# A change to a kernel

A Trainium2 kernel in Tile. Each change is traced through the code before it is run; then its result is given, and at the end why.

## The inputs

From the reference program:

~~~python
D_MODEL = 1024
BATCH = 1
SEQ = 1024
DEPTH = 2
GRID_W = 64
CTX_LEN = 256
MIX_WIDTH = D_MODEL
F_GROUPS = 4
F_CH = MIX_WIDTH // 2 // F_GROUPS
F_WIDTH = F_GROUPS * F_CH
H_DIFF = 4
DH = MIX_WIDTH // 2 // H_DIFF // 2
DV = 2 * DH
QK_WIDTH = H_DIFF * 2 * DH
ATT_WIDTH = H_DIFF * DV
F0 = 0
Q0 = F0 + F_WIDTH
K0 = Q0 + QK_WIDTH
V0 = K0 + QK_WIDTH
G0 = V0 + ATT_WIDTH
EVEN_IN = G0 + MIX_WIDTH
CONV_WIDTH = MIX_WIDTH
CONV_K = 3
ODD_IN = 4 * CONV_WIDTH
N_EVEN = (DEPTH + 1) // 2
N_ODD = DEPTH // 2
ROPE_BASE = 10000.0
Q_BLOCK = 128
EPS = 1e-6
ATTN_SCALE = DH ** -0.5
kernel_name = "hybrid_fourier_diffattn_shortconv_dit"
_drawn_inputs = setup_inputs
def setup_inputs(seed: int = 0) -> dict:
    key = jax.random.key(seed)
    ks = jax.random.split(key, 20)
    f32 = jnp.float32
    D = D_MODEL
    nrm = lambda k, shape, s: (jax.random.normal(k, shape, f32) * s)
    return {
        "x": nrm(ks[0], (BATCH, SEQ, D), 1.0),
        "c": nrm(ks[1], (BATCH, D), 1.0),
        "ctx": nrm(ks[2], (BATCH, CTX_LEN, D), 1.0),
        "c_ctx": nrm(ks[3], (D,), 1.0),
        "norm_g": 1.0 + nrm(ks[4], (DEPTH, D), 0.02),
        "ada_w": nrm(ks[5], (DEPTH, D, 3 * D), D ** -0.5),
        "ada_b": nrm(ks[6], (DEPTH, 3 * D), 0.01),
        "even_w_in": nrm(ks[7], (N_EVEN, D, EVEN_IN), D ** -0.5),
        "even_q_norm": 1.0 + nrm(ks[8], (N_EVEN, DH), 0.02),
        "even_k_norm": 1.0 + nrm(ks[9], (N_EVEN, DH), 0.02),
        "even_lambda_q1": nrm(ks[10], (N_EVEN, DH), 0.1),
        "even_lambda_k1": nrm(ks[11], (N_EVEN, DH), 0.1),
        "even_lambda_q2": nrm(ks[12], (N_EVEN, DH), 0.1),
        "even_lambda_k2": nrm(ks[13], (N_EVEN, DH), 0.1),
        "even_subln": 1.0 + nrm(ks[14], (N_EVEN, DV), 0.02),
        "even_w_out": nrm(ks[15], (N_EVEN, MIX_WIDTH, D), MIX_WIDTH ** -0.5),
        "odd_w_in": nrm(ks[16], (N_ODD, D, ODD_IN), D ** -0.5),
        "odd_conv_w": nrm(ks[17], (N_ODD, CONV_K, CONV_WIDTH), CONV_K ** -0.5),
        "odd_w_out": nrm(ks[18], (N_ODD, CONV_WIDTH, D), CONV_WIDTH ** -0.5),
    }
def setup_inputs(seed=0):
    import zlib
    import numpy as np
    out = dict(_drawn_inputs(seed))
    spreads = {}
    factors = {'even_q_norm': 8.0,
     'even_k_norm': 8.0,
     'even_lambda_q1': 8.0,
     'even_lambda_q2': 3.592,
     'even_subln': 7.583}
    for name, (base, spread) in spreads.items():
        noise = np.random.default_rng([zlib.crc32(name.encode()), seed]).standard_normal(out[name].shape)
        drawn = base * np.exp(spread * noise) if base else spread * noise
        out[name] = __import__('jax').numpy.asarray(drawn.astype(out[name].dtype))
    for name, factor in factors.items():
        out[name] = (out[name] * factor).astype(out[name].dtype)
    return out
~~~

## The kernel

This version passes the check below. Parts that the changes do not touch are left out, as marked.

~~~python
from contextlib import ExitStack
import numpy as np
import concourse.bass as bass
import concourse.tile as tile
from concourse import mybir
F32 = mybir.dt.float32
F32R = mybir.dt.float32r
AF = mybir.ActivationFunctionType
ALU = mybir.AluOpType
AX = mybir.AxisListType
PSUM = bass.MemoryType.PSUM
ENG = mybir.EngineType
MANUAL = {ENG.PE, ENG.DVE, ENG.Activation, ENG.Pool}
P = 128
D = 1024
T = 1024
TC = 256
KT = 8
NTC = TC // P
NK = NTC + T // P
NKEY = NK * P
NH = 4
EPS = 1e-6
LAM0 = 0.2
NB = 512
POOLK = 256
S_C, S_G, S_B, S_CW, S_SUB, S_QG, S_KG, S_L = 0, 16, 32, 80, 104, 105, 169, 233
S_N = 489
def block_kernel(tc, A):
# ... lines 30 to 32 left out
    def opn(name, side="left", space=None):
        kw = dict(name=name, bufs=1, side=side, reuse_waits="tile")
        if space is not None:
            kw["space"] = space
        cm = tc.tile_pool(**kw)
        pools[name] = (cm, cm.__enter__())
        return pools[name][1]
    def cls(*names):
        for n in names:
            pools.pop(n)[0].__exit__(None, None, None)
    f32 = lambda t: t.bitcast(F32)
    const = opn("const")
    wp = opn("w")
    hp = opn("h")
    pst = opn("pst", space=PSUM)
    acc = opn("acc", space=PSUM)
    adap = opn("ada", "right")
    hcp = opn("hc", "right")
    small = const.tile([P, S_N], F32, name="small")
    nc.sync.dma_start(out=small, in_=A["small"])
    cst = const.tile([P, 2 + P], F32, name="cst")
    nc.sync.dma_start(out=cst, in_=A["cst"])
    sel, ident = cst[:, 0:2], cst[:, 2:2 + P]
    ones = const.tile([P, P], F32, name="ones")
    nc.vector.memset(ones, 1.0)
    mhalf = const.tile([P, 8], F32, name="mhalf")
    nc.vector.memset(mhalf, -0.5)
    ones_dv = const.tile([P, 1], F32, name="ones_dv")
    nc.vector.memset(ones_dv, 1.0 / P)
    xs = [[None] * KT for _ in range(2)]
    def load_x(half):
        for k in range(KT):
            t = hp.tile([P, NB], F32, name="xt", tag="h", bufs=33)
            nc.sync.dma_start(out=t, in_=A["xT"][k, :, half * NB:(half + 1) * NB])
            xs[half][k] = t
    cs = const.tile([P, KT, 32], F32, name="cs")
# ... lines 69 to 71 left out
    shiftc = [const.tile([P, KT, 2], F32, name=f"shift{L}") for L in range(2)]
    sc = [const.tile([P, KT, 2], F32, name=f"sc{L}") for L in range(2)]
    gate = [const.tile([P, KT], F32, name=f"gate{L}") for L in range(2)]
    bias1 = const.tile([P, 2, KT], F32, name="bias1")
# ... lines 76 to 78 left out
    def ada_load(L, j):
        ts = []
        for q in range(2):
            t = adap.tile([P, 4, NB], F32, name="ada_raw", bufs=3)
            nc.sync.dma_start(out=t, in_=A["ada"][L, j, q])
            ts.append(t)
        return ts
    def ada_mul(L, j, ts=None):
        ts = ts or ada_load(L, j)
        ps = pst.tile([P, NB], F32, name="ps_ada", tag="t", bufs=2)
        for kk in range(2):
            for i in range(4):
                k = 2 * i + kk
                nc.tensor.matmul(ps[32 * i:32 * i + 32, :], lhsT=cs[:, k, :], rhs=ts[k // 4][:, k % 4, :],
                                 start=kk == 0, stop=kk == 1)
        ev = post.tile([P, NB], F32, name="ada_ev", tag="o", bufs=3)
        nc.scalar.copy(out=ev, in_=ps)
        return ev
    def ada_col(L, j, ev):
        ps2 = pst.tile([P, 8], F32, name="ps_col", tag="t", bufs=2)
# ... lines 99 to 119 left out
    wpools = [[wp, 6]]
    wq, W, wsrc = [], [], []
    def wraw():
        if wsrc:
            raw = wp.tile([P, P * KT], F32, name="wraw", bufs=2)
            nc.sync.dma_start(out=raw, in_=wsrc.pop(0))
            wq.append(raw)
    def wnext(n=1, eng=nc.gpsimd):
        for _ in range(n):
            if not wq:
                return
            raw = wq.pop(0)
            pool, nhi = wpools[0]
            wpools.append(wpools.pop(0))
            hi = pool.tile([P, P * KT], F32R, name="whi", bufs=nhi)
            nc.scalar.copy(out=hi, in_=raw)
            lo = pool.tile([P, P * KT], F32R, name="wlo", bufs=nhi)
            eng.tensor_tensor(out=lo, in0=raw, in1=f32(hi), op=ALU.subtract)
            W.append((hi, lo))
            wraw()
    def rms_sum(tiles, n, pool):
        a = pool.tile([P, NB], F32, name="ssq", tag="th", bufs=2)
        for k, t in enumerate(tiles):
            if k == 0:
                nc.scalar.activation(out=a[:, :n], in_=t, func=AF.Square)
            else:
                sq = pool.tile([P, NB], F32, name="sq", tag="o", bufs=3)
                nc.scalar.activation(out=sq[:, :n], in_=t, func=AF.Square)
                nc.vector.tensor_add(out=a[:, :n], in0=a[:, :n], in1=sq[:, :n])
        return token_sums(a, n)
    def token_sums(a, n):
        ps = pst.tile([P, 8], F32, name="ps_ss", tag="t", bufs=2)
        for i in range(n // P):
            nc.tensor.matmul(ps[:, i:i + 1], lhsT=a[:, i * P:(i + 1) * P], rhs=ones[:, 0:1], start=True, stop=True)
        return ps
    def rms_diag(ps, n, pool, tag):
        nt = n // P
        rs = const.tile([P, 4], F32, name="rs", bufs=2)
        nc.vector.tensor_scalar(out=rs[:, :nt], in0=ps[:, :nt], scalar1=1.0 / D, scalar2=EPS,
                                op0=ALU.mult, op1=ALU.add)
        nc.gpsimd.tensor_tensor(out=rs[:, :nt], in0=rs[:, :nt], in1=mhalf[:, :nt], op=ALU.pow)
        dg = pool.tile([P, NB], F32, name="dg", tag=tag[0], bufs=tag[1])
        nc.vector.tensor_tensor(out=dg[:, :n].rearrange("p (t q) -> p t q", t=nt),
                                in0=ident.unsqueeze(1).broadcast_to([P, nt, P]),
                                in1=rs[:, :nt].unsqueeze(2).broadcast_to([P, nt, P]), op=ALU.mult)
        return dg
    def rms_rows(dg, n, pool, tag):
        psr = pst.tile([P, NB], F32, name="ps_r", tag="t", bufs=2)
        nc.tensor.matmul(psr[:, :n], lhsT=ones, rhs=dg[:, :n], start=True, stop=True)
        r = pool.tile([P, NB], F32, name="r", tag=tag[0], bufs=tag[1])
        nc.scalar.copy(out=r[:, :n], in_=psr[:, :n])
        return r
    def modulated(x, n, L, k, col, pool, tag, bufs, eng=nc.vector):
        nc.scalar.activation(out=x, in_=x, func=AF.Identity, scale=sc[L][:, k, col:col + 1],
                             bias=shiftc[L][:, k, col:col + 1])
        hi = pool.tile([P, n], F32R, name="hhi", tag=tag, bufs=bufs)
        nc.scalar.copy(out=hi, in_=x)
        lo = pool.tile([P, n], F32R, name="hlo", tag=tag, bufs=bufs)
        eng.tensor_tensor(out=lo, in0=x, in1=f32(hi), op=ALU.subtract)
        return hi, lo
    post = opn("post", "right")
    lw = post.tile([P, 2, 64], F32, name="lw", tag="sqk", bufs=1)
    l4 = small[:, S_L:S_L + 256].rearrange("p (v d) -> p v d", v=4)
    l2 = const.tile([P, 2], F32, name="l2")
    neglam = const.tile([P, 1], F32, name="neglam")
# ... lines 185 to 189 left out
    g08 = const.tile([P, 1], F32, name="g08")
    nc.vector.tensor_scalar(out=g08, in0=small[:, S_SUB:S_SUB + 1], scalar1=1.0 - LAM0, scalar2=None, op0=ALU.mult)
    gains = post.tile([P, 2, 64], F32, name="gains")
# ... lines 193 to 197 left out
    vd = tc.dram_tile((NH, P, NK, P), F32, name="vd")
    def proj_step(ps, tt, c, k):
        if tt < NTC:
            hh, hl = (a[:, tt * P:(tt + 1) * P] for a in HC[k])
        else:
            half, o = divmod(tt - NTC, 4)
            hh, hl = (a[:, o * P:(o + 1) * P] for a in H[half][k])
        whi, wlo = (w[:, (k % 2) * NB:(k % 2 + 1) * NB] for w in W[(0, 4, 8, 20)[c] + k // 2])
        nc.tensor.matmul(ps, lhsT=hh, rhs=whi, start=k == 0, stop=False)
        nc.tensor.matmul(ps, lhsT=hh, rhs=wlo, start=False, stop=False)
        nc.tensor.matmul(ps, lhsT=hl, rhs=whi, start=False, stop=k == KT - 1)
    def proj_tok(tt, c):
        ps = acc.tile([P, NB], F32, name="ps_tok", tag="acc", bufs=6)
        for k in range(KT):
            proj_step(ps, tt, c, k)
        return ps
    def qk_a(ps, w, tt):
        sq = post.tile([P, NB], F32, name="sqk", bufs=1)
        nc.scalar.activation(out=sq, in_=ps, func=AF.Square)
        s8 = post.tile([P, 8], F32, name="s8", bufs=2)
# ... lines 218 to 220 left out
        kn = post.tile([P, NB], F32, name="kn", bufs=2)
# ... lines 222 to 225 left out
        if not ctx_:
            t = tt - NTC
            t1, t2 = gt[w]
            o = post.tile([P, NB], F32, name="ko", tag="o", bufs=3)
# ... lines 230 to 237 left out
        for b in range(2):
            od = post.tile([P, 4, 2, 64], F32, name="od", bufs=4)
# ... lines 240 to 249 left out
    def qk_b(ods, w, tt):
        for b, od in enumerate(ods):
            pt = pst.tile([P, NB], F32, name="ps_t", tag="t", bufs=2)
            for a in range(4):
                nc.tensor.transpose(pt[:, a * P:(a + 1) * P], od[:, a].rearrange("p r d -> p (r d)"), ident)
            th = post.tile([P, NB], F32R, name="th", tag="th", bufs=2)
# ... lines 256 to 258 left out
            if w == 1:
                tl = post.tile([P, NB], F32R, name="tl", tag="tl", bufs=2)
# ... lines 261 to 266 left out
    man = tc.manual_schedule(engines={ENG.PE})
# ... lines 268 to 270 left out
    HC = [None] * KT
    H = [[None] * KT for _ in range(2)]
    def normed(tiles, n, eng=nc.vector):
        r = rms_rows(rms_diag(rms_sum(tiles, n, post), n, post, ("sqk", 1)), n, post, ("tl", 2))
        for t in tiles:
            eng.tensor_tensor(out=t, in0=t, in1=r[:, :n], op=ALU.mult)
    xc = []
    for k in range(KT):
        t = hcp.tile([P, TC], F32, name="xc", tag="hc", bufs=17)
        nc.sync.dma_start(out=t, in_=A["ctxT"][k])
        xc.append(t)
    rope = wp.tile([P, 2, KT, 64], F32, name="rope", tag="whi", bufs=6)
# ... lines 283 to 291 left out
    accs = [acc.tile([P, NB], F32, name="ps_tok", tag="acc", bufs=6) for _ in first]
    fins = []
    gt = {}
    for w in range(2):
        t1 = post.tile([P, KT, 64], F32, name=f"gt1_{w}")
        nc.gpsimd.tensor_tensor(out=t1, in0=rope[:, 0], in1=gains[:, w:w + 1, :].broadcast_to([P, KT, 64]),
                                op=ALU.mult)
        t2 = post.tile([P, KT, 64], F32, name=f"gt2_{w}")
# ... lines 300 to 307 left out
    def mod0(j):
        for k in (2 * j, 2 * j + 1):
            HC[k] = modulated(xc[k], TC, 0, k, 1, hcp, "hc", 17)
        for k in (2 * j, 2 * j + 1):
            H[0][k] = modulated(xs[0][k], NB, 0, k, 0, hp, "h", 33)
    def steps(j, tiles):
        for i in tiles:
            for k in (2 * j, 2 * j + 1):
                proj_step(accs[i], first[i], 0, k)
# ... lines 317 to 344 left out
    def ada_some():
        if evs:
            ada_col(*evs.pop())
        if adas:
            L, j = adas.pop(0)
            evs.append((L, j, ada_mul(L, j, alds.pop())))
            if adas:
                alds.append(ada_load(*adas[0]))
    wnext(2)
    for i, tt in enumerate(first):
        fins.append(qk_a(accs[i], 1, tt))
    for tt in range(len(first), NK):
# ... lines 357 to 359 left out
    for tt in range(NK):
# ... lines 361 to 364 left out
        ps = proj_tok(tt, 1)
        v = post.tile([P, NB], F32, name="vo", tag="o", bufs=3)
        nc.scalar.copy(out=v, in_=ps)
# ... lines 368 to 372 left out
    for tt in range(NTC, NK):
# ... lines 374 to 382 left out
    def proj_feat(w, rhs, half):
        ps = acc.tile([P, NB], F32, name="ps_feat", tag="acc", bufs=6)
        whi, wlo = w
        for k in range(KT):
            a, b = whi[:, k * P:(k + 1) * P], wlo[:, k * P:(k + 1) * P]
            nc.tensor.matmul(ps, lhsT=a, rhs=rhs[half][k][0], start=k == 0, stop=False)
            nc.tensor.matmul(ps, lhsT=a, rhs=rhs[half][k][1], start=False, stop=False)
            nc.tensor.matmul(ps, lhsT=b, rhs=rhs[half][k][0], start=False, stop=k == KT - 1)
        return ps
    def gate_tile(f, pool, bufs=2):
        w = W[12 + f]
        for half in range(2):
            ps = proj_feat(w, H, half)
            s = pool.tile([P, NB], F32, name="sg_o", tag="o", bufs=bufs)
            nc.scalar.activation(out=s, in_=ps, func=AF.Silu)
            nc.sync.dma_start(out=sgd[f, :, half * NB:(half + 1) * NB], in_=s)
            if fins:
                qk_b(*fins.pop(0))
            if evs:
                ada_some()
# ... lines 403 to 406 left out
    tabs = ftab.tile([P, 4, 4, NB], F32R, name="tabs")
    for i in range(4):
        nc.gpsimd.dma_start(out=tabs[:, i], in_=A["dft"][i])
    ftx = ftab.tile([P, NB + 2], F32R, name="ftx")
    nc.gpsimd.dma_start(out=ftx, in_=A["dftx"])
    zodd, alt = ftx[:, 0:NB], ftx[:, NB:NB + 2]
    cht = ftab.tile([P, 4, P], F32R, name="cht")
# ... lines 414 to 419 left out
    EO = [ftab.tile([P, 4, NB], F32R, name=f"eo{i}") for i in range(4)]
    for n in range(4):
        psa = proj_tok(NTC + n, 3)
        a = ge.tile([P, NB], F32, name="fa", bufs=2)
        nc.scalar.copy(out=a, in_=psa)
        psb = proj_tok(NTC + n + 4, 3)
        for i, op in enumerate((ALU.add, ALU.subtract)):
            e = ge.tile([P, NB], F32, name=f"fe{i}", bufs=1)
            nc.vector.tensor_tensor(out=e, in0=a, in1=psb, op=op)
            nc.scalar.copy(out=EO[2 * i][:, n, :], in_=e)
            nc.vector.tensor_sub(out=EO[2 * i + 1][:, n, :], in0=e, in1=f32(EO[2 * i][:, n, :]))
    cls("h", "w")
    wp = opn("w")
    wpools[:] = [[wp, 2]]
    del W[:]
    wsrc += [A["wo0"][f] for _ in range(2) for f in range(KT)] \
        + [A["wodd"][ct, i] for ct in range(KT) for i in (1, 2, 3, 0)] + [A["wo1"][f] for f in range(KT)]
    wraw()
    wraw()
    ap_ = opn("at")
    fev = opn("fev", "right")
    def split(pool, src, n, name, bufs=1):
        hi = pool.tile([P, n], F32R, name=name + "h", bufs=bufs)
        nc.scalar.copy(out=hi, in_=src)
        lo = pool.tile([P, n], F32R, name=name + "l", bufs=bufs)
        nc.vector.tensor_sub(out=lo, in0=src, in1=f32(hi))
        return hi, lo
    def fft_a(g):
        cs_ = slice(g * P, (g + 1) * P)
        sg = fev.tile([P, T], F32, name="sgf", bufs=1)
        nc.sync.dma_start(out=sg, in_=sgd[g])
        pc = acc.tile([P, NB], F32, name="ps_gc", tag="acc", bufs=6)
        ps = acc.tile([P, NB], F32, name="ps_gs", tag="acc", bufs=6)
        p5 = pst.tile([P, 8], F32, name="ps_g5", tag="t", bufs=2)
        for i, (pp, th, tl) in enumerate(((pc, 0, 1), (ps, 2, 3))):
# ... lines 455 to 465 left out
        ch, cl = split(fev, pc, NB, "gc", 2)
# ... lines 467 to 469 left out
    def fft_b(g, sg, ch, cl, sh, sl, dh, dl):
        pe = acc.tile([P, NB], F32, name="ps_fe", tag="acc", bufs=6)
        po = acc.tile([P, NB], F32, name="ps_fo", tag="acc", bufs=6)
        p6 = pst.tile([P, 8], F32, name="ps_f5", tag="t", bufs=2)
        for pp, a, b, i, n in ((pe, ch, cl, 0, NB), (po, sh, sl, 2, NB), (p6, dh, dl, 0, 2)):
# ... lines 475 to 477 left out
        e = fev.tile([P, NB], F32, name="fee", bufs=1)
        nc.scalar.copy(out=e, in_=pe)
        fo = fev.tile([P, T], F32, name="fo", bufs=2)
# ... lines 481 to 494 left out
    yao = opn("yao", "right")
    pp = opn("pp", "right")
    av = opn("av", "right")
    Yh, Yl = [[None] * KT for _ in range(2)], [[None] * KT for _ in range(2)]
    CH = ((0, 512), (512, 512), (1024, 256))
    S = [sco.tile([P, 3 * NB], F32, name=f"S{m}") for m in range(2)]
    NG = 2 * NH
    NQ = 4 * NG
    preps, tiles, z0s, groups = {}, {}, {}, {}
    def att_prep(h):
        v = ap_.tile([P, NKEY], F32, name="v", bufs=2)
        ks, qs = [], []
        for m in range(2):
            a = 2 * h + m
            qq = ap_.tile([P, T], F32R, name="qq", bufs=4)
            nc.gpsimd.dma_start(out=qq, in_=qd[a].rearrange("p t d -> p (t d)"))
            kk = [ap_.tile([P, NKEY], F32R, name=n, bufs=4) for n in ("kh", "kl")]
            for i in range(2):
                nc.gpsimd.dma_start(out=kk[i], in_=kd[i, a].rearrange("p t d -> p (t d)"))
            ks.append(kk)
            qs.append(qq)
        nc.sync.dma_start(out=v, in_=vd[h].rearrange("p t d -> p (t d)"))
        preps[h] = (ks, qs, v)
    def score(i, m):
        ks, qs, _ = preps[i // 8]
        q = qs[m][:, (i % 8) * P:(i % 8 + 1) * P]
        for c0, cn in CH:
            kc = slice(c0, c0 + cn)
            nc.tensor.matmul(S[m][:, kc], lhsT=q, rhs=ks[m][0][:, kc], start=True, stop=False)
            nc.tensor.matmul(S[m][:, kc], lhsT=q, rhs=ks[m][1][:, kc], start=False, stop=True)
    def rowmax(i, m):
        nm = av.tile([P, 1], F32, name=f"nm{m}", bufs=2)
        nc.vector.tensor_reduce(out=nm, in_=S[m][:, :NKEY], op=ALU.max, axis=AX.X, negate=True)
        tiles[i, m, "nm"] = nm
    def expo(i, m):
        p = (pp, av)[m].tile([P, NKEY], F32, name=f"p{m}", bufs=(8, 2)[m])
        if m == 0:
            if i % 4 == 0:
                z0s[i // 4] = av.tile([P, 4], F32, name="z0", bufs=3)
            z = z0s[i // 4][:, i % 4:i % 4 + 1]
        else:
            z = av.tile([P, 1], F32, name="z1", bufs=2)
        nc.scalar.activation(out=p, in_=S[m][:, :NKEY], func=AF.Exp, bias=tiles.pop((i, m, "nm")), accum_out=z)
        tiles[i, m] = (p, z)
    def combine(i):
        p0, z0 = tiles[i, 0]
        p1, z1 = tiles.pop((i, 1))
        c = av.tile([P, 1], F32, name="cc", bufs=2)
        nc.vector.reciprocal(out=c, in_=z1)
        nc.vector.scalar_tensor_tensor(out=c, in0=c, scalar=neglam, in1=z0, op0=ALU.mult, op1=ALU.mult)
        ks = slice(NKEY - POOLK, NKEY)
# ... lines 546 to 548 left out
        ks = slice(0, NKEY - POOLK)
        nc.vector.scalar_tensor_tensor(out=p0[:, ks], in0=p1[:, ks], scalar=c, in1=p0[:, ks], op0=ALU.mult,
                                       op1=ALU.add)
    def unit_t(g, k):
        if g == NG - 1:
            pt = S[k % 2][:, (k // 2 % 3) * NB:(k // 2 % 3 + 1) * NB]
        else:
            pt = pst.tile([P, NB], F32, name="ps_t", tag="t", bufs=2)
        for i in range(4):
            nc.tensor.transpose(pt[:, i * P:(i + 1) * P], tiles[4 * g + i, 0][0][:, k * P:(k + 1) * P], ident)
        at = av.tile([P, NB], F32, name="aT", bufs=3)
        nc.scalar.copy(out=at, in_=pt)
        groups[g, k] = at
    def unit_a(g, k):
        if k == 0:
            groups[g] = pst.tile([P, NB], F32, name="ps_av", tag="t", bufs=2)
        v = preps[g // 2][2]
        nc.tensor.matmul(groups[g], lhsT=v[:, k * P:(k + 1) * P], rhs=groups.pop((g, k)),
                         start=k == 0, stop=k == NK - 1)
    def units(g, what):
        if 0 <= g < NG:
            for w in what.split():
                (unit_t if w[0] == "t" else unit_a)(g, int(w[1:]))
    def fin_a(g):
        f, half = NH + g // 2, g % 2
        sg = av.tile([P, NB], F32, name="sga", bufs=2)
        nc.sync.dma_start(out=sg, in_=sgd[f, :, half * NB:(half + 1) * NB])
        o = av.tile([P, NB], F32, name="o", bufs=2)
        pav = groups.pop(g)
        nc.scalar.copy(out=o, in_=pav)
        sq = av.tile([P, NB], F32, name="osq", bufs=1)
        nc.scalar.activation(out=sq, in_=pav, func=AF.Square)
        zz = av.tile([P, 4], F32, name="zz", bufs=2)
# ... lines 582 to 585 left out
    def fin_b(g):
        sg, o, sq, zz = groups[g, "f"]
        ps = pst.tile([P, 8], F32, name="ps_ss", tag="t", bufs=2)[:, 0:4]
        for t in range(4):
            nc.tensor.matmul(ps[:, t:t + 1], lhsT=sq[:, t * P:(t + 1) * P], rhs=ones_dv, start=True, stop=True)
        nc.vector.tensor_tensor(out=zz, in0=ps, in1=zz, op=ALU.add)
        nc.gpsimd.tensor_tensor(out=zz, in0=zz, in1=mhalf[:, 0:4], op=ALU.pow)
        dg = av.tile([P, NB], F32, name="odg", bufs=2)
        nc.gpsimd.tensor_tensor(out=dg.rearrange("p (t q) -> p t q", t=4),
                                in0=ident.unsqueeze(1).broadcast_to([P, 4, P]),
                                in1=zz.unsqueeze(2).broadcast_to([P, 4, P]), op=ALU.mult)
        groups[g, "f"].append(dg)
    def fin_c(g):
        dg = groups[g, "f"][4]
        psr = pst.tile([P, NB], F32, name="ps_r", tag="t", bufs=2)
        nc.tensor.matmul(psr, lhsT=ones, rhs=dg, start=True, stop=True)
        groups[g, "f"].append(psr)
    def fin_d(g):
        f, half = NH + g // 2, g % 2
        sg, o, _, _, _, psr = groups.pop((g, "f"))
        nc.vector.scalar_tensor_tensor(out=o, in0=o, scalar=g08, in1=psr, op0=ALU.mult, op1=ALU.mult)
        nc.gpsimd.tensor_tensor(out=o, in0=o, in1=sg, op=ALU.mult)
        yh = yao.tile([P, NB], F32R, name="yh", tag="y", bufs=16)
        nc.scalar.copy(out=yh, in_=o)
        yl = yao.tile([P, NB], F32R, name="yl", tag="y", bufs=16)
        nc.gpsimd.tensor_tensor(out=yl, in0=o, in1=f32(yh), op=ALU.subtract)
        Yh[half][f], Yl[half][f] = yh, yl
    U1 = ("a7 t9 a8 a9", "t1 a0", "a2 t4", "t6 a5")
    U2 = ("t0", "t2 a1 t3", "a3 t5 a4", "t7 a6 t8")
    def fo_split(src, tiles4):
        for j, (half, g) in enumerate(tiles4):
            yh, yl = (t[:, (j % 2) * NB:(j % 2 + 1) * NB] for t in tiles4[half, g])
            nc.scalar.copy(out=yh, in_=src[half, g])
            nc.gpsimd.tensor_tensor(out=yl, in0=src[half, g], in1=f32(yh), op=ALU.subtract)
            Yh[half][g], Yl[half][g] = yh, yl
    with tc.manual_schedule(engines=MANUAL):
        att_prep(0)
        wnext(2)
        for i in range(NQ + 5):
            g, r = divmod(i, 4)
            on = i < NQ
            if i % 8 == 1 and i // 8 + 1 < NH:
                att_prep(i // 8 + 1)
            if r == 1 and 0 <= g - 2 < NG:
                fin_b(g - 2)
            if on:
                score(i, 0)
            if 0 < i <= NQ:
                expo(i - 1, 1)
            units(g - 1 if r else g - 2, U1[r])
            if r == 0 and 0 <= g - 2 < NG:
                fin_a(g - 2)
# ... lines 638 to 646 left out
            if i == NQ:
                src, ys = {}, {}
                for g2 in (0, 2):
                    st = av.tile([P, NKEY], F32, name="src", tag="p1", bufs=2)
                    yt = [pp.tile([P, NKEY], F32R, name="yfo", tag="p0", bufs=8) for _ in range(2)]
# ... lines 652 to 662 left out
            if i == NQ + 2:
                fo_split(src, ys)
    cls("sco")
    man = tc.manual_schedule(engines={ENG.PE})
    man.__enter__()
    acc = opn("acc", space=PSUM)
    Y = [[None] * KT for _ in range(2)]
    x1d = tc.dram_tile((KT, P, T), F32, name="x1d")
    x1 = [[None] * KT for _ in range(2)]
    H1 = [[None] * KT for _ in range(2)]
    ps0 = {}
    hsl = [slice(0, NB), slice(NB, T)]
    def out0(half, f, ps):
        xr = mp.tile([P, NB], F32, name="xr", bufs=2)
        nc.sync.dma_start(out=xr, in_=A["xT"][f, :, hsl[half]])
        t = hp.tile([P, NB], F32, name="x1", tag="h", bufs=33)
        nc.vector.scalar_tensor_tensor(out=t, in0=ps, scalar=gate[0][:, f:f + 1], in1=xr, op0=ALU.mult,
                                       op1=ALU.add)
        x1[half][f] = t
        nc.sync.dma_start(out=x1d[f, :, hsl[half]], in_=t)
        if f == 0:
            nc.scalar.activation(out=ssq[half], in_=t, func=AF.Square)
        else:
            s = mp.tile([P, NB], F32, name="x1sq", bufs=1)
            nc.scalar.activation(out=s, in_=t, func=AF.Square)
            nc.gpsimd.tensor_tensor(out=ssq[half], in0=ssq[half], in1=s, op=ALU.add)
    def stats1(half):
        ps = token_sums(ssq[half], NB)
        return rms_diag(ps, NB, mp, ("xr", 2))
    def mod1(half, dg):
        r = rms_rows(dg, NB, mp, ("r", 1))
        for k in range(KT):
            nc.vector.tensor_mul(out=x1[half][k], in0=x1[half][k], in1=r)
            H1[half][k] = modulated(x1[half][k], NB, 1, k, 0, hp, "h", 33)
    ybuf = [(Yh[0][k], Yl[0][k]) for k in range(KT)]
    def y0(half, ks):
        for k in ks:
            Y[half][k] = (Yh[half][k], Yl[half][k])
    y0(0, range(KT))
    pend = [proj_feat(W[0], Y, 0), proj_feat(W[1], Y, 0)]
    fin_b(NG - 1)
    wnext()
    pend.append(proj_feat(W[2], Y, 0))
    fin_c(NG - 1)
    fin_d(NG - 1)
    cls("at", "av")
    yfo = opn("yfo", "right")
    mp = opn("m")
    hp = opn("h")
    ssq = [mp.tile([P, NB], F32, name=f"x1ss{half}") for half in range(2)]
    src, ys = {}, {}
    for g2 in (0, 2):
        st = yfo.tile([P, T], F32, name="src", bufs=2)
        yt = [yfo.tile([P, T], F32R, name="yfo", bufs=4) for _ in range(2)]
        for j in range(2):
            src[1, g2 + j] = st[:, j * NB:(j + 1) * NB]
            ys[1, g2 + j] = yt
            nc.sync.dma_start(out=src[1, g2 + j], in_=fod[g2 + j, :, NB:T])
    fo_split(src, ys)
    for half in range(2):
        y0(half, range(KT))
        for f in range(KT):
            if half == 0 or f < KT - 1:
                wnext()
            if pend:
                ps = pend.pop(0)
            else:
                ps = proj_feat(W[half * KT + f], Y, half)
            out0(half, f, ps)
            if half == 1 and f == 0:
                dg = stats1(0)
            if half == 1 and f == 1:
                mod1(0, dg)
    cls("yfo", "pp", "yao")
    w2 = opn("w2")
    wpools[:] = [[w2, 2], [w2, 2], [wp, 2], [wp, 2]]
    y1p = opn("y1", "right")
    cp = opn("cv", "right")
    Y1 = [[None] * KT for _ in range(2)]
    for ct in range(KT):
        u = cp.tile([P, T], F32, name="u", bufs=1)
        s = cp.tile([P, T], F32, name="s", bufs=1)
        b = cp.tile([P, T], F32, name="b", bufs=1)
        order = [(i, half) for half in range(2) for i in range(4)] if ct == 0 else \
                [(i, half) for i in range(4) for half in range(2)]
        for i, half in order:
            if ct == 0 and half == 1 and i == 0:
                mod1(1, dg)
            if half == 0:
                wnext(eng=nc.vector)
            ps = proj_feat(W[16 + 4 * ct + i], H1, half)
            if ct == 0 and half == 0 and i == 1:
                dg = stats1(1)
            hs = hsl[half]
            if i == 0:
                nc.scalar.copy(out=u[:, hs], in_=ps)
            elif i == 1:
                nc.vector.tensor_mul(out=u[:, hs], in0=u[:, hs], in1=ps)
            elif i == 2:
                nc.scalar.activation(out=s[:, hs], in_=ps, func=AF.Silu)
            else:
                nc.vector.tensor_mul(out=b[:, hs], in0=s[:, hs], in1=ps)
        v = cp.tile([P, T], F32, name="v", bufs=1)
        cw = [small[:, S_CW + 3 * ct + i:S_CW + 3 * ct + i + 1] for i in range(3)]
        nc.vector.tensor_scalar(out=v, in0=u, scalar1=cw[1], scalar2=None, op0=ALU.mult)
        for i, pairs in ((0, ((1, 0, 512), (513, 514, 510), (1023, 512, 1))),
                         (2, ((0, 1, 512), (514, 513, 510), (512, 1023, 1)))):
            for d, q, n in pairs:
                nc.vector.scalar_tensor_tensor(out=v[:, d:d + n], in0=u[:, q:q + n], scalar=cw[i],
                                               in1=v[:, d:d + n], op0=ALU.mult, op1=ALU.add)
        for half in range(2):
            nc.vector.tensor_mul(out=v[:, hsl[half]], in0=v[:, hsl[half]], in1=b[:, hsl[half]])
            yh = y1p.tile([P, NB], F32R, name="yh", tag="y", bufs=32)
            nc.scalar.copy(out=yh, in_=v[:, hsl[half]])
            yl = y1p.tile([P, NB], F32R, name="yl", tag="y", bufs=32)
            nc.vector.tensor_sub(out=yl, in0=v[:, hsl[half]], in1=f32(yh))
            Y1[half][ct] = (yh, yl)
    for f in range(KT):
        w = W[48 + f]
        wnext(eng=nc.vector)
        for half in range(2):
            xr = mp.tile([P, NB], F32, name="xr", bufs=2)
            nc.sync.dma_start(out=xr, in_=x1d[f, :, hsl[half]])
            ps = proj_feat(w, Y1, half)
            o = cp.tile([P, NB], F32, name="out", bufs=2)
            nc.vector.scalar_tensor_tensor(out=o, in0=ps, scalar=gate[1][:, f:f + 1], in1=xr, op0=ALU.mult,
                                           op1=ALU.add)
            nc.sync.dma_start(out=A["out"][f, :, hsl[half]], in_=o)
    man.__exit__(None, None, None)
    cls("cv", "y1", "w2", "h", "m", "w", "acc", "pst", "const")
_PERM = np.concatenate([np.arange(512), [512], np.arange(1023, 512, -1)])
def _hi(a):
    a = np.ascontiguousarray(a, np.float32)
    b = a.view(np.uint32)
    r = (b + 0x7FF + ((b >> 12) & 1)) & np.uint32(0xFFFFF000)
    return r.astype(np.uint32).view(np.float32)
def _split(a):
    h = _hi(a)
    return h, _hi((a - h).astype(np.float32))
def _constants():
    f = np.float32
# ... lines 804 to 816 left out
    C, S = np.cos(ang), np.sin(ang)
# ... lines 818 to 828 left out
    sc = 1 / np.sqrt(1024 * 128)
# ... lines 830 to 839 left out
    cw = x["odd_conv_w"][0].T.reshape(8, P, 3).transpose(1, 0, 2).reshape(P, 24)
# ... lines 841 to 859 left out
def kernel(**inputs):
# ... lines 861 to 863 left out
    arrays, A = {}, {}
    for name, a in _layout(inputs).items():
        arrays[f"in_{name}_dram"] = a
        A[name] = nc.dram_tensor(f"in_{name}_dram", a.shape, mybir.dt.from_np(a.dtype), kind="ExternalInput").ap()
    A["out"] = nc.dram_tensor("out_0_dram", (KT, P, T), F32, kind="ExternalOutput").ap()
# ... lines 869 to 876 left out
~~~

## The check

Each version is built for the chip and then run in the instruction-level simulator with its race detector on. The run must end, and the outputs must be finite and agree with the reference within bounds. A version can fail by a data race, a semaphore race, a deadlock, NaN or inf, wrong values, a read of memory that it has not written, or a refusal by the build. The simulator fills memory that was never written with NaN and refuses most reads of bytes that still belong to an earlier tile. Tile gives a tile its slot at its first write; tiles of one tag take their slots in the order in which the code first writes them, while other ready work may be reordered; a deadlock over slots is found when the kernel is built.

## Change 1, to the kernel above

~~~diff
--- before.py
+++ after.py
@@ -430,10 +430,22 @@
             nc.vector.tensor_sub(out=EO[2 * i + 1][:, n, :], in0=e, in1=f32(EO[2 * i][:, n, :]))
     cls("h", "w")
     wp = opn("w")
-    wpools[:] = [[wp, 2]]
+    wpools = [wp]
     del W[:]
-    wsrc += [A["wo0"][f] for _ in range(2) for f in range(KT)] \
-        + [A["wodd"][ct, i] for ct in range(KT) for i in (1, 2, 3, 0)] + [A["wo1"][f] for f in range(KT)]
+    wsrc += [A["wo0"][f] for _ in range(2) for f in range(KT)]
+    def w0next(n=1):
+        for _ in range(n):
+            if wq:
+                raw = wq.pop(0)
+                w = []
+                for i in range(2):
+                    src = raw[:, i * NB:(i + 1) * NB]
+                    o = wp.tile([P, 2, NB], F32R, name="wop", bufs=4)
+                    nc.scalar.copy(out=o[:, 0, :], in_=src)
+                    nc.gpsimd.tensor_tensor(out=o[:, 1, :], in0=src, in1=f32(o[:, 0, :]), op=ALU.subtract)
+                    w.append(o)
+                W.append(w)
+                wraw()
     wraw()
     wraw()
     ap_ = opn("at")
@@ -620,7 +632,7 @@
             Yh[half][g], Yl[half][g] = yh, yl
     with tc.manual_schedule(engines=MANUAL):
         att_prep(0)
-        wnext(2)
+        w0next(2)
         for i in range(NQ + 5):
             g, r = divmod(i, 4)
             on = i < NQ
@@ -666,130 +678,311 @@
     man = tc.manual_schedule(engines={ENG.PE})
     man.__enter__()
     acc = opn("acc", space=PSUM)
-    Y = [[None] * KT for _ in range(2)]
     x1d = tc.dram_tile((KT, P, T), F32, name="x1d")
-    x1 = [[None] * KT for _ in range(2)]
-    H1 = [[None] * KT for _ in range(2)]
-    ps0 = {}
     hsl = [slice(0, NB), slice(NB, T)]
     def out0(half, f, ps):
+        hs = hsl[half]
         xr = mp.tile([P, NB], F32, name="xr", bufs=2)
-        nc.sync.dma_start(out=xr, in_=A["xT"][f, :, hsl[half]])
-        t = hp.tile([P, NB], F32, name="x1", tag="h", bufs=33)
+        nc.sync.dma_start(out=xr, in_=A["xT"][f, :, hs])
+        if half == 0:
+            x1.append(xp.tile([P, T], F32, name="x1", tag="x1", bufs=KT))
+        t = x1[f][:, hs]
         nc.vector.scalar_tensor_tensor(out=t, in0=ps, scalar=gate[0][:, f:f + 1], in1=xr, op0=ALU.mult,
                                        op1=ALU.add)
-        x1[half][f] = t
-        nc.sync.dma_start(out=x1d[f, :, hsl[half]], in_=t)
+        nc.sync.dma_start(out=x1d[f, :, hs], in_=t)
         if f == 0:
             nc.scalar.activation(out=ssq[half], in_=t, func=AF.Square)
         else:
             s = mp.tile([P, NB], F32, name="x1sq", bufs=1)
             nc.scalar.activation(out=s, in_=t, func=AF.Square)
-            nc.gpsimd.tensor_tensor(out=ssq[half], in0=ssq[half], in1=s, op=ALU.add)
+            nc.vector.tensor_add(out=ssq[half], in0=ssq[half], in1=s)
     def stats1(half):
-        ps = token_sums(ssq[half], NB)
-        return rms_diag(ps, NB, mp, ("xr", 2))
-    def mod1(half, dg):
-        r = rms_rows(dg, NB, mp, ("r", 1))
-        for k in range(KT):
-            nc.vector.tensor_mul(out=x1[half][k], in0=x1[half][k], in1=r)
-            H1[half][k] = modulated(x1[half][k], NB, 1, k, 0, hp, "h", 33)
-    ybuf = [(Yh[0][k], Yl[0][k]) for k in range(KT)]
+        return rms_diag(token_sums(ssq[half], NB), NB, mp, ("xr", 2))
+    def part(src, pool, tag, bufs, eng):
+        o = pool.tile([P, 2, NB], F32R, name=tag, bufs=bufs)
+        nc.scalar.copy(out=o[:, 0, :], in_=src)
+        eng.tensor_tensor(out=o[:, 1, :], in0=src, in1=f32(o[:, 0, :]), op=ALU.subtract)
+        return o
+    def mod1(half, ks, r):
+        for k in ks:
+            t = x1[k][:, hsl[half]]
+            nc.vector.tensor_mul(out=t, in0=t, in1=r)
+            nc.scalar.activation(out=t, in_=t, func=AF.Identity, scale=sc[1][:, k, 0:1], bias=shiftc[1][:, k, 0:1])
+    Y = [[None] * KT for _ in range(2)]
     def y0(half, ks):
         for k in ks:
             Y[half][k] = (Yh[half][k], Yl[half][k])
+    def proj_feat2(w, half):
+        ps = acc.tile([P, NB], F32, name="ps_feat", tag="acc", bufs=6)
+        for k in range(KT):
+            a, b = (w[k // 4][:, i, (k % 4) * P:(k % 4 + 1) * P] for i in range(2))
+            nc.tensor.matmul(ps, lhsT=a, rhs=Y[half][k][0], start=k == 0, stop=False)
+            nc.tensor.matmul(ps, lhsT=a, rhs=Y[half][k][1], start=False, stop=False)
+            nc.tensor.matmul(ps, lhsT=b, rhs=Y[half][k][0], start=False, stop=k == KT - 1)
+        return ps
     y0(0, range(KT))
-    pend = [proj_feat(W[0], Y, 0), proj_feat(W[1], Y, 0)]
+    pend = [proj_feat2(W[0], 0), proj_feat2(W[1], 0)]
     fin_b(NG - 1)
-    wnext()
-    pend.append(proj_feat(W[2], Y, 0))
+    w0next()
+    pend.append(proj_feat2(W[2], 0))
     fin_c(NG - 1)
     fin_d(NG - 1)
     cls("at", "av")
-    yfo = opn("yfo", "right")
     mp = opn("m")
-    hp = opn("h")
-    ssq = [mp.tile([P, NB], F32, name=f"x1ss{half}") for half in range(2)]
+    hA = opn("hA")
+    xp = opn("x1")
+    x1 = []
+    ssq = [mp.tile([P, NB], F32, name="x1ss", bufs=2) for half in range(2)]
     src, ys = {}, {}
     for g2 in (0, 2):
-        st = yfo.tile([P, T], F32, name="src", bufs=2)
-        yt = [yfo.tile([P, T], F32R, name="yfo", bufs=4) for _ in range(2)]
+        st = hA.tile([P, T], F32, name="src", tag="B1", bufs=4)
+        yt = [pp.tile([P, NKEY], F32R, name="yfo", tag="p0", bufs=8) for _ in range(2)]
         for j in range(2):
             src[1, g2 + j] = st[:, j * NB:(j + 1) * NB]
             ys[1, g2 + j] = yt
             nc.sync.dma_start(out=src[1, g2 + j], in_=fod[g2 + j, :, NB:T])
     fo_split(src, ys)
+    BSRC = {1: 0, 2: 2, 3: 3, 4: 2, 5: 0, 6: 0, 7: 1}
+    def bop(p, x, k, eng=None, tt=True):
+        q = [t[:, h] for t in (x[k], x[k + 4 if p not in (1, 5) else k]) for h in hsl]
+        if tt:
+            i = {5: (0, 1, 0), 7: (1, 3, 1), 6: (0, 3, 0), 4: (2, 2, 0)}.get(p)
+            if i:
+                nc.vector.tensor_tensor(out=q[i[0]], in0=q[i[1]], in1=q[i[2]], op=ALU.subtract)
+        B[p][k] = part(q[BSRC[p]], hA if p < 3 else hB, f"B{p}", 4, eng or nc.vector)
+    B = {i: [None] * 4 for i in range(1, 8)}
+    w2 = opn("w2")
+    wpools[:] = [wp, wp, wp, wp, w2, w2]
+    raws, wops, s1 = {}, {}, {}
+    NGR = 20
+    def wload(g):
+        if g < NGR:
+            raws[g] = []
+            for i in range(2):
+                pool = (wp, w2)[g % 2]
+                t = pool.tile([P, KT * P], F32, name="wraw", bufs=2)
+                if g < 16:
+                    nc.sync.dma_start(out=t, in_=A["wodd"][g // 2, ((1, 2), (3, 0))[g % 2][i]])
+                else:
+                    nc.sync.dma_start(out=t, in_=A["wo1"][2 * (g - 16) + i])
+                raws[g].append(t)
+    def wop(g, p):
+        lo, hi = slice(0, NB), slice(NB, T)
+        a, b = raws[g]
+        tt = lambda out, x, y, op: nc.gpsimd.tensor_tensor(out=out, in0=x, in1=y, op=op)
+        if p == 1:
+            src = a[:, lo]
+        elif p == 2:
+            src = a[:, hi]
+        elif p == 5:
+            src = s1[g] = w2.tile([P, NB], F32, name="s1", bufs=1)
+            tt(src, b[:, lo], b[:, hi], ALU.add)
+        elif p == 6:
+            tt(b[:, lo], a[:, lo], b[:, lo], ALU.subtract)
+            src = a[:, lo]
+            tt(src, s1.pop(g), src, ALU.subtract)
+        elif p == 7:
+            src = b[:, lo]
+        elif p == 4:
+            src = b[:, hi]
+        else:
+            src = a[:, hi]
+            tt(src, src, a[:, lo], ALU.subtract)
+        pool = wpools[0]
+        wpools.append(wpools.pop(0))
+        wops[g, p] = part(src, pool, "wop", 4 if pool is wp else 2, nc.gpsimd if p in (4, 7) else nc.vector)
+        if p == 3:
+            wload(g + 2)
+    banks = {}
+    def product(g, p, mid=None):
+        bank = "ZXZYXYXX"[p]
+        start = p in (1, 5, 2)
+        more = not start
+        if start:
+            banks[g, bank] = acc.tile([P, NB], F32, name="ps" + bank, bufs={"X": 3, "Y": 2, "Z": 1}[bank])
+        ps, w = banks[g, bank], wops.pop((g, p))
+        for k in range(4):
+            if mid and k == mid[0]:
+                mid[1]()
+            a, b = (w[:, i, k * P:(k + 1) * P] for i in range(2))
+            x = B[p][k]
+            nc.tensor.matmul(ps, lhsT=a, rhs=x[:, 0, :], start=start and k == 0, stop=False, skip_group_check=more)
+            nc.tensor.matmul(ps, lhsT=a, rhs=x[:, 1, :], start=False, stop=False, skip_group_check=more)
+            nc.tensor.matmul(ps, lhsT=b, rhs=x[:, 0, :], start=False, stop=k == 3,
+                             skip_group_check=more)
+        (finish1 if g < 16 else finish2)(g, p)
+    part22 = {}
+    us, ysd = {}, []
+    def finish1(g, p):
+        ct, gated = divmod(g, 2)
+        X, Y_, Z = (banks.get((g, i)) for i in "XYZ")
+        if p == 1:
+            us[g] = xp.tile([P, T], F32, name="y", tag="x1", bufs=KT) if gated else \
+                cp.tile([P, T], F32, name="u", bufs=1)
+        t = us[g]
+        h0, h1 = t[:, 0:NB], t[:, NB:T]
+        if p == 1:
+            nc.scalar.copy(out=h0, in_=X)
+        elif p == 2:
+            nc.vector.tensor_tensor(out=h0, in0=h0, in1=Z, op=ALU.add)
+            if gated:
+                nc.scalar.activation(out=h0, in_=h0, func=AF.Silu)
+        elif p == 6:
+            nc.scalar.copy(out=h1, in_=X)
+        elif p == 7:
+            c = part22[g] = mp.tile([P, NB], F32, name="c22", tag="xr", bufs=2)
+            nc.scalar.copy(out=c, in_=X)
+            nc.vector.tensor_tensor(out=c, in0=c, in1=Y_, op=ALU.add)
+        elif p == 4:
+            nc.vector.tensor_tensor(out=h0, in0=h0, in1=X, op=ALU.mult)
+        elif p == 3:
+            nc.vector.tensor_tensor(out=h1, in0=h1, in1=Y_, op=ALU.add)
+            if gated:
+                nc.scalar.activation(out=h1, in_=h1, func=AF.Silu)
+            nc.vector.tensor_tensor(out=h1, in0=h1, in1=part22.pop(g), op=ALU.mult)
+            if gated:
+                conv(ct, us[g - 1], t)
+    def conv(ct, u, y):
+        cw = [small[:, S_CW + 3 * ct + i:S_CW + 3 * ct + i + 1] for i in range(3)]
+        terms = (((0, ((1, 0, 511),)), (2, ((0, 1, 512),))),
+                 ((0, ((512, 511, 1), (513, 514, 510), (1023, 512, 1))), (2, ((514, 513, 510), (512, 1023, 1)))))
+        for half in range(2):
+            o = half * NB
+            v = mp.tile([P, NB], F32, name="v", tag="x1ss", bufs=2)
+            nc.vector.tensor_scalar(out=v, in0=u[:, hsl[half]], scalar1=cw[1], scalar2=None, op0=ALU.mult)
+            for i, pairs in terms[half]:
+                for d, q, n in pairs:
+                    nc.vector.scalar_tensor_tensor(out=v[:, d - o:d - o + n], in0=u[:, q:q + n], scalar=cw[i],
+                                                   in1=v[:, d - o:d - o + n], op0=ALU.mult, op1=ALU.add)
+            nc.vector.tensor_mul(out=y[:, hsl[half]], in0=y[:, hsl[half]], in1=v)
+        ysd.append(y)
+    xres = {}
+    def finish2(g, p):
+        f = 2 * (g - 16)
+        X, Y_, Z = (banks.get((g, i)) for i in "XYZ")
+        def take(ps, i, q):
+            if q not in xres:
+                pool, tag, bufs = slots[q[0] - f][q[1]]
+                xr = xres[q] = pool.tile([P, NB], F32, name="out", tag=tag, bufs=bufs)
+                nc.sync.dma_start(out=xr, in_=x1d[q[0], :, hsl[q[1]]])
+            xr = xres[q]
+            nc.vector.scalar_tensor_tensor(out=xr, in0=ps, scalar=gate[1][:, q[0]:q[0] + 1], in1=xr, op0=ALU.mult,
+                                           op1=ALU.add)
+            if i:
+                nc.sync.dma_start(out=A["out"][q[0], :, hsl[q[1]]], in_=xr)
+        if p == 1:
+            take(X, 0, (f, 0))
+        elif p == 2:
+            take(Z, 1, (f, 0))
+        elif p == 6:
+            take(X, 0, (f, 1))
+        elif p == 7:
+            take(X, 0, (f + 1, 1))
+            take(Y_, 1, (f + 1, 1))
+        elif p == 4:
+            take(X, 1, (f + 1, 0))
+        elif p == 3:
+            take(Y_, 1, (f, 1))
+    order = [(0, 1), (0, 2), (1, 1), (1, 2), (0, 5), (1, 5), (0, 6), (1, 6), (0, 7), (1, 7), (0, 4), (0, 3)]
+    for g in range(2, 16):
+        order += [(g, 1), (g - 1, 4), (g, 5), (g - 1, 3), (g, 6), (g, 2), (g, 7)]
+    order += [(16, 1), (15, 4), (16, 5), (15, 3), (17, 1), (17, 5), (16, 2), (16, 6), (16, 7), (17, 2), (16, 4),
+              (17, 6), (16, 3), (17, 7)]
+    for g in range(18, 20):
+        order += [(g, 1), (g - 1, 4), (g, 5), (g - 1, 3), (g, 6), (g, 2), (g, 7)]
+    order += [(19, 4), (19, 3)]
+    assert sorted(order) == [(g, p) for g in range(NGR) for p in range(1, 8)]
     for half in range(2):
         y0(half, range(KT))
         for f in range(KT):
             if half == 0 or f < KT - 1:
-                wnext()
+                w0next()
+            if half == 1 and f == KT - 2:
+                wload(0)
+                wload(1)
             if pend:
                 ps = pend.pop(0)
             else:
-                ps = proj_feat(W[half * KT + f], Y, half)
+                ps = proj_feat2(W[half * KT + f], half)
+            if half == 1 and f == KT - 1:
+                for q in order[:5]:
+                    wop(*q)
+                man.__exit__(None, None, None)
+                man = tc.manual_schedule(engines=MANUAL)
+                man.__enter__()
             out0(half, f, ps)
             if half == 1 and f == 0:
                 dg = stats1(0)
             if half == 1 and f == 1:
-                mod1(0, dg)
-    cls("yfo", "pp", "yao")
-    w2 = opn("w2")
-    wpools[:] = [[w2, 2], [w2, 2], [wp, 2], [wp, 2]]
-    y1p = opn("y1", "right")
+                r = rms_rows(dg, NB, mp, ("r", 1))
+                mod1(0, range(KT), r)
+                for k in range(4):
+                    bop(1, x1, k)
+                for k in range(4):
+                    bop(2, x1, k)
+    cls("acc", "pp", "yao")
+    acc = opn("wacc", space=PSUM)
+    hB = opn("hB", "right")
     cp = opn("cv", "right")
-    Y1 = [[None] * KT for _ in range(2)]
-    for ct in range(KT):
-        u = cp.tile([P, T], F32, name="u", bufs=1)
-        s = cp.tile([P, T], F32, name="s", bufs=1)
-        b = cp.tile([P, T], F32, name="b", bufs=1)
-        order = [(i, half) for half in range(2) for i in range(4)] if ct == 0 else \
-                [(i, half) for i in range(4) for half in range(2)]
-        for i, half in order:
-            if ct == 0 and half == 1 and i == 0:
-                mod1(1, dg)
-            if half == 0:
-                wnext(eng=nc.vector)
-            ps = proj_feat(W[16 + 4 * ct + i], H1, half)
-            if ct == 0 and half == 0 and i == 1:
-                dg = stats1(1)
-            hs = hsl[half]
-            if i == 0:
-                nc.scalar.copy(out=u[:, hs], in_=ps)
-            elif i == 1:
-                nc.vector.tensor_mul(out=u[:, hs], in0=u[:, hs], in1=ps)
-            elif i == 2:
-                nc.scalar.activation(out=s[:, hs], in_=ps, func=AF.Silu)
-            else:
-                nc.vector.tensor_mul(out=b[:, hs], in0=s[:, hs], in1=ps)
-        v = cp.tile([P, T], F32, name="v", bufs=1)
-        cw = [small[:, S_CW + 3 * ct + i:S_CW + 3 * ct + i + 1] for i in range(3)]
-        nc.vector.tensor_scalar(out=v, in0=u, scalar1=cw[1], scalar2=None, op0=ALU.mult)
-        for i, pairs in ((0, ((1, 0, 512), (513, 514, 510), (1023, 512, 1))),
-                         (2, ((0, 1, 512), (514, 513, 510), (512, 1023, 1)))):
-            for d, q, n in pairs:
-                nc.vector.scalar_tensor_tensor(out=v[:, d:d + n], in0=u[:, q:q + n], scalar=cw[i],
-                                               in1=v[:, d:d + n], op0=ALU.mult, op1=ALU.add)
-        for half in range(2):
-            nc.vector.tensor_mul(out=v[:, hsl[half]], in0=v[:, hsl[half]], in1=b[:, hsl[half]])
-            yh = y1p.tile([P, NB], F32R, name="yh", tag="y", bufs=32)
-            nc.scalar.copy(out=yh, in_=v[:, hsl[half]])
-            yl = y1p.tile([P, NB], F32R, name="yl", tag="y", bufs=32)
-            nc.vector.tensor_sub(out=yl, in0=v[:, hsl[half]], in1=f32(yh))
-            Y1[half][ct] = (yh, yl)
-    for f in range(KT):
-        w = W[48 + f]
-        wnext(eng=nc.vector)
-        for half in range(2):
-            xr = mp.tile([P, NB], F32, name="xr", bufs=2)
-            nc.sync.dma_start(out=xr, in_=x1d[f, :, hsl[half]])
-            ps = proj_feat(w, Y1, half)
-            o = cp.tile([P, NB], F32, name="out", bufs=2)
-            nc.vector.scalar_tensor_tensor(out=o, in0=ps, scalar=gate[1][:, f:f + 1], in1=xr, op0=ALU.mult,
-                                           op1=ALU.add)
-            nc.sync.dma_start(out=A["out"][f, :, hsl[half]], in_=o)
+    slots = (((mp, "x1ss", 2), (mp, "xr", 2)), ((mp, "r", 1), (cp, "u", 1)))
+    LEAD = 5
+    wop(1, 5)
+    late = {}
+    def stats_mid():
+        late["dg"] = stats1(1)
+    def rows_mid():
+        late["r"] = rms_rows(late["dg"], NB, mp, ("r", 1))
+    def chain():
+        for i in range(9):
+            if i < 8:
+                mod1(1, [i], late["r"])
+            if i:
+                q, k = (5, 6)[(i - 1) // 4], (i - 1) % 4
+                bop(q, x1, k, nc.gpsimd if q == 5 or k % 2 else nc.vector)
+            if i == 4:
+                yield
+        yield
+    ch = chain()
+    product(0, 1)
+    wop(0, 6)
+    product(0, 2, (2, stats_mid))
+    wop(1, 6)
+    product(1, 1, (2, rows_mid))
+    next(ch)
+    product(1, 2)
+    product(0, 5)
+    product(1, 5)
+    wop(0, 7)
+    next(ch)
+    wop(1, 7)
+    product(0, 6)
+    product(1, 6)
+    for q in (7, 4, 3):
+        for k in range(4):
+            bop(q, x1, k, (nc.gpsimd, nc.vector)[k % 2])
+        if q == 7:
+            man.__exit__(None, None, None)
+            man = tc.manual_schedule(engines={ENG.PE})
+            man.__enter__()
+    wn = 10
+    for n, (g, p) in enumerate(order):
+        if n < 8:
+            continue
+        while wn < min(n + LEAD + 1, len(order)):
+            wop(*order[wn])
+            wn += 1
+        product(g, p)
+        hook = {(15, 1): (1, 0, 4), (15, 5): (5, 0, 4), (15, 6): (6, 0, 3), (15, 2): (2, 0, 3), (15, 7): (7, 0, 3),
+                (15, 4): (4, 0, 3), (15, 3): (3, 0, 3)}
+        if (g, p) in hook:
+            q, k0, k1 = hook[g, p]
+            for k in range(k0, k1):
+                bop(q, ysd, k, nc.gpsimd)
+        if (g, p) == (15, 3):
+            for q in (2, 6, 7, 4, 3):
+                bop(q, ysd, 3)
     man.__exit__(None, None, None)
-    cls("cv", "y1", "w2", "h", "m", "w", "acc", "pst", "const")
+    cls("cv", "hB", "w2", "x1", "hA", "m", "w", "wacc", "pst", "const")
 _PERM = np.concatenate([np.arange(512), [512], np.arange(1023, 512, -1)])
 def _hi(a):
     a = np.ascontiguousarray(a, np.float32)
~~~

### Trace

1. Hunks, in diff order.
   - Weight hunk: `wpools = [wp]`; `wsrc` is cut to 16 `wo0` loads. `w0next` writes `wop` tiles [P, 2, 512] in `wp`, bufs 4.
   - Attention: `wnext(2)` becomes `w0next(2)`.
   - `out0`: x1 becomes eight [P, T] tiles in pool `x1`, tag `x1`, bufs KT. `ssq` moves to tag `x1ss`, bufs 2, and its sum moves to DVE.
   - New helpers `part`, `proj_feat2`, and `mod1` rewritten; the yfo buffers move to `pp` tag `p0`; `src` takes `hA` tag `B1`.
   - `bop`, `wload`, `wop`, `product`, `finish1`, `conv`, `finish2`: a seven-product scheme, with `s1` bufs=1 in `w2`, and PSUM X 3, Y 2, Z 1.
   - Schedule: `order`, a MANUAL region from half 1, f 7, then a handwritten prologue, `chain`, the main loop and the hooks.

2. Names and Python. `wpools = [wp]` replaces a list of pairs, and `wnext` would fail to unpack it, but no later call to `wnext` remains. `x1`, `B`, `s1`, `acc` are locals read by closures after assignment. `us[g - 1]` in `finish1` for g=1 is set by (0,1). `order` is counted: the first 12 entries give g=0 all seven products and g=1 all but 4 and 3. Each g=2..15 block adds five of its own and (g-1,4), (g-1,3). The 16/17 block adds 15's two, seven of 16 and five of 17. 18 and 19 continue, and the tail closes 19. That is 140 entries, so the assert holds.

3. Is the algebra right? Call the weights A11=a lo, A12=a hi, A21=b lo, A22=b hi, and the activations q0..q3 = B11, B12, B21, B22. `bop`: 5 gives q0=B12-B11=T1, 7 gives q1=B22-B12=T3, 6 gives q0=B22-T1=T2, 4 gives q2=B21-T2=-T4. `wop`: 5 gives A21+A22, 6 gives b lo=A11-A21 and a lo=S1-A11=S2, 7 takes b lo, 3 gives A12-S2.
   Bank string "ZXZYXYXX": X holds P1, then +P6, +P7, +A22(-T4); Y holds P5 then P3; Z holds P2. C11=P1+Z, C12=X(after 6)+Y(after 3), C22=X(after 7)+Y(P5), C21=X(after 4). These match `finish1`. The sources (1,2) and (3,0) keep the old pairing of u with 1·2 and silu(3)·0. The algebra closes.

4. PSUM. X, Y, Z take 3+2+1 banks, and `pst` keeps 2, eight in all. Only products 1, 5, 2 start a group, each in its own bank, so no `first_mm` clears another group's bits (the Trainium skill's PSUM page puts the clearing at bank × quadrant). Reading X between P6 and P7 is a synchronised read of a partial sum, which that page allows on hardware, and every product ends with a matmul that has `stop=True`. (2,5) needs Y of g=0, done at (0,3). Closed.

5. Weight slots `wop`. The rotation is four slots of `wp`, two of `w2`. The five `wop` calls in half 1 fill (0,1), (0,2), (1,1), (1,2), (0,5); `wop(1, 5)` takes the sixth. `wop(0, 6)` is the seventh and follows `product(0, 1)` in the code. No cycle from these slots.

6. SBUF at the last phase, in bytes: w 4·4096+2·4096=24576; w2 8192+8192+2048=18432; x1 32768; m 12288 (xr, x1ss two each, x1sq, r); hA 32768; hB 20·4096=81920; cv 4096. Sum 206848. The printed const tiles add about 4480 before padding, giving 211328 against about 208 KiB. It fits on what is printed, with about 1.5 KiB to spare before padding; lines left out may add const tiles.

7. Slot `s1`. Line: `src = s1[g] = w2.tile([P, NB], F32, name="s1", bufs=1)`. Prologue trips:
   - `wop(0,5)`, from `for q in order[:5]`: Pool writes s1[0], and `part` reads it.
   - `man = tc.manual_schedule(engines=MANUAL)`; MANUAL contains `ENG.Pool`.
   - `wop(1, 5)`: Pool `tt(src, b[:, lo], b[:, hi], ALU.add)` is the first write of s1[1]. The one slot belongs to s1[0].
   - s1[0]'s last reader is `tt(src, s1.pop(g), src, ALU.subtract)` in `wop(0, 6)`, also Pool, and it comes after `product(0, 1)`.
   Could Pool take (0,6) first? Both are issued under MANUAL, before the `man.__exit__` at `if q == 7`, so Pool keeps code order. The add waits for the release of s1[0], and that release waits for an instruction queued behind the add. This is a cycle on one engine.

8. Would the same pattern at 16/17 matter? `(17, 5)` precedes `(16, 6)` in `order`, but there only PE is manual, so Pool may take the (16,6) subtract first. That place closes.

9. Slots of tag `x1`. Eight x1 tiles fill bufs=KT. `finish1` at p == 1 with g=1 makes `us[g] = xp.tile([P, T], F32, name="y", tag="x1", bufs=KT)`, the ninth, and `nc.scalar.copy(out=h0, in_=X)` writes it first. This comes from `product(1, 1, (2, rows_mid))`. Is x1[0] dead by then? No: `next(ch)` comes after it, and its first step is `mod1(1, [0], late["r"])`, which multiplies x1[0] on DVE and runs `nc.scalar.activation(out=t, in_=t, ...)` on it. `bop` 5, 6, 7, 4 and 3 also use x1[0] later.
   Activation is in MANUAL. The copy waits for the release of x1[0], which needs an Activation instruction behind the copy. This is a second, independent cycle.

10. Does `mid` rescue this? `mid[1]()` runs inside `product`, at k == 2; `rows_mid` produces only `r`. `mod1` for half 1 is called only from `chain`. Nothing moves it ahead of the copy.

11. Remaining places. `conv` covers the old terms: half 0 gets (1,0,511), and half 1 gets (512,511,1), (513,514,510), (1023,512,1); the +1 terms match as well. `v` reuses tag `x1ss` after `stats1(1)` has read ssq[1]. In `finish2`, C11, C12, C21, C22 go to (f,0), (f,1), (f+1,0), (f+1,1) as step 3 requires. Pool instructions in `wop` touch SBUF only, so the rule against GpSimd on PSUM holds.

12. Weighing. The arithmetic, banks and space close on the printed lines. Steps 7 and 9 each give a wait that an engine held to code order cannot satisfy, on every schedule. Slot allocation comes before any simulated value, so the forecast is a deadlock over slots, found when the kernel is built: at `wop(1, 5)` over `s1`, with the `y` tile over `x1` behind it.

Verdict before the run: it deadlocks (chance of passing: 4 in 100).

### Result

The version deadlocked.

~~~text
DeadlockException: Deadlock detected!
Tile wraw_6156 (needed by I-6157, InstDMACopy from kernel.py::765) is waiting for a slot of tag 'wraw' (without tag= or offset=, a tile's tag is its name) of pool 'w2' (bufs=2); all of that tag's slots are held by wraw_5759, wraw_5761.
Tile wraw_6107 (needed by I-6108, InstDMACopy from kernel.py::765) is waiting for a slot of tag 'wraw' (without tag= or offset=, a tile's tag is its name) of pool 'w' (bufs=2); all of that tag's slots are held by wraw_5755, wraw_5757.
Tile s1_5859 (needed by I-5860, InstTensorTensor from kernel.py::772) is waiting for a slot of tag 's1' (without tag= or offset=, a tile's tag is its name) of pool 'w2' (bufs=1); all of that tag's slots are held by s1_5832.
If the tiles on a line above must be live at the same time, raise bufs= for their tag or give some of them another tag.
  line 1062, in kernel: with tile.TileContext(nc, schedule_with_timeline_sim=True) as tc:
~~~

## Trying a fix

Step 7 found it: `s1_5859`, wanted at kernel.py::772, is `wop(1, 5)`'s sum, and `s1_5832` is `wop(0, 5)`'s. Step 9's `y` tile has the same cause. A repair must free Pool, DVE and Activation from code order; more buffers would exceed step 6's space.

~~~diff
--- before.py
+++ after.py
@@ -908,7 +908,4 @@
                 for q in order[:5]:
                     wop(*q)
-                man.__exit__(None, None, None)
-                man = tc.manual_schedule(engines=MANUAL)
-                man.__enter__()
             out0(half, f, ps)
             if half == 1 and f == 0:
@@ -961,8 +958,4 @@
         for k in range(4):
             bop(q, x1, k, (nc.gpsimd, nc.vector)[k % 2])
-        if q == 7:
-            man.__exit__(None, None, None)
-            man = tc.manual_schedule(engines={ENG.PE})
-            man.__enter__()
     wn = 10
     for n, (g, p) in enumerate(order):
~~~

With only PE held to code order, Pool can run the `(0, 6)` subtract before the second `s1` sum. The `y` copy can wait for `bop(4, x1, 0)`, which needs no later matmul; only `product(1, 6)` waits for that copy. No space is added. The remaining risks are the narrow SBUF margin under unprinted lines, a slot cycle further along in `order`, and numeric error of the seven-product scheme. A pass is more likely than not. Chance of passing: 72 in 100.

The patched version passed the check.

The run confirms that the build ends and the values agree; it does not test either deletion alone, and the patched version was not run on a chip. The patch cures the fault and gives up the change's second `MANUAL` region. "A repair must free Pool, DVE and Activation" is false for `s1`: `wop(1, 5)` could follow `wop(0, 6)` with Pool manual. "only `product(1, 6)` waits" is false too: `product(2, 2)` waits for the Z add behind that copy.

## Why change 1 failed

The rule comes from the code and the message: an engine under a manual schedule cannot pass a slot wait to reach the instruction that frees the slot. Before the change this phase held only PE to code order and there was no `s1`. The tiles `hhi` and `hlo` of `modulated` shared the tag of x1, but PE does not write them.

On a chip. The build stops while the instructions are being ordered, so no program exists and nothing reaches a chip.

The trace in hindsight. The forecast was right, and step 7 decided it with the tile and slot that the message names; the message names no engine, but the waiting InstTensorTensor is the Pool add.

One clause of step 9 is false: "`bop` 5, 6, 7, 4 and 3 also use x1[0] later". `bop(3, x1, 0)` takes `q[3]`, the upper half of x1[4]; of these, 5, 6, 7 and 4 use x1[0].

The second cycle in step 9 still follows from `mod1(1, [0], ...)`. The message does not list it, likely because Activation already stops at the copy of the operand made from the second `s1`; that cycle alone was not run. The patched version holds neither Activation nor DVE to code order, so the cycle is gone there.

Step 8 agrees with the run: the patched version keeps the order at 16/17 with one `s1` slot, and it builds. The totals 140, 206848 and 211328 recount correctly. Step 6 left unseen const tiles open; the patched version leaves the pool sizes as they were and passes, so the space suffices.

To carry over. When a change prepares operands for several groups ahead under a manual schedule, take each tag whose slots are used again and find the first write of the next tile. Check that nothing which the release of the old tile needs stands in code order behind that write on a manual engine, or behind an instruction on another manual engine that waits for that write. Include tiles of a new name that share an old tag, such as y on `x1`.
